# A change to a kernel

A Trainium2 kernel in Tile. Each change is traced through the code before it is run; then its result is given, and at the end why.

## The inputs

From the reference program:

~~~python
D_MODEL = 1024
BATCH = 1
SEQ = 1024
DEPTH = 2
EXPAND = 2
D_INNER = EXPAND * D_MODEL
N_MEM = 256
EPS = 1e-6
NEG = -1e30
BIG = 1e30
POOL_WINDOWS = (2, 4, 8, 16)
POOL_WIDTH = 3 * D_INNER // 8
POOL_GROUP = POOL_WIDTH // len(POOL_WINDOWS)
RET_HEADS = 4
RET_DK = 128
RET_DV = 192
RET_CHUNK = 128
ROPE_BASE = 10000.0
MEM_HEADS = 4
MEM_DH = 128
MEM_WIDTH = MEM_HEADS * MEM_DH
NSA_HEADS = 12
NSA_KV = 2
NSA_HPG = NSA_HEADS // NSA_KV
NSA_DH = 128
CMP_BLOCK = 32
CMP_STRIDE = 16
CMP_HIDDEN = 256
SLC_BLOCK = 64
SLC_TOPK = 8
WINDOW = 512
NSA_QBLOCK = 32
REL_BUCKETS = 32
REL_MAX_DIST = 128
EVEN_SPLITS = (POOL_WIDTH, RET_HEADS * RET_DK, RET_HEADS * RET_DK, RET_HEADS * RET_DV, MEM_WIDTH, D_INNER)
ODD_SPLITS = (NSA_HEADS * NSA_DH,) + (NSA_KV * NSA_DH,) * 6 + (3 * NSA_HEADS, MEM_WIDTH, D_INNER)
EVEN_COLS = sum(EVEN_SPLITS)
ODD_COLS = sum(ODD_SPLITS)
kernel_name = 'hybrid_pool_retention_nsa_memory'
_drawn_inputs = setup_inputs
def setup_inputs(seed: int = 0) -> dict:
    key = jax.random.key(seed)
    ks = jax.random.split(key, 20)
    n_even = (DEPTH + 1) // 2
    n_odd = DEPTH // 2
    def nrm(k, shape, scale):
        return scale * jax.random.normal(k, shape, jnp.float32)
    return {
        'x': nrm(ks[0], (BATCH, SEQ, D_MODEL), 1.0),
        'mem': nrm(ks[1], (BATCH, N_MEM, D_MODEL), 1.0),
        'norm_g': 1.0 + nrm(ks[2], (DEPTH, D_MODEL), 0.05),
        'final_g': 1.0 + nrm(ks[3], (D_MODEL,), 0.05),
        'mem_norm_g': 1.0 + nrm(ks[4], (D_MODEL,), 0.05),
        'rel_bias': nrm(ks[5], (REL_BUCKETS, NSA_HEADS), 0.5),
        'ev_w_in': nrm(ks[6], (n_even, D_MODEL, EVEN_COLS), D_MODEL ** -0.5),
        'ev_pool_w': nrm(ks[7], (n_even, len(POOL_WINDOWS), POOL_GROUP, POOL_GROUP), POOL_GROUP ** -0.5),
        'ev_pool_scale': 1.0 + nrm(ks[8], (n_even, POOL_WIDTH), 0.1),
        'ev_w_mem_kv': nrm(ks[9], (n_even, D_MODEL, 2 * MEM_WIDTH), D_MODEL ** -0.5),
        'ev_w_out': nrm(ks[10], (n_even, D_INNER, D_MODEL), D_INNER ** -0.5),
        'od_w_in': nrm(ks[11], (n_odd, D_MODEL, ODD_COLS), D_MODEL ** -0.5),
        'od_cmp_pe': nrm(ks[12], (n_odd, 2, CMP_BLOCK, NSA_DH), 0.1),
        'od_cmp_w1': nrm(ks[13], (n_odd, 2, CMP_BLOCK * NSA_DH, CMP_HIDDEN), (CMP_BLOCK * NSA_DH) ** -0.5),
        'od_cmp_b1': nrm(ks[14], (n_odd, 2, CMP_HIDDEN), 0.01),
        'od_cmp_w2': nrm(ks[15], (n_odd, 2, CMP_HIDDEN, NSA_DH), CMP_HIDDEN ** -0.5),
        'od_w_mem_kv': nrm(ks[16], (n_odd, D_MODEL, 2 * MEM_WIDTH), D_MODEL ** -0.5),
        'od_w_out': nrm(ks[17], (n_odd, D_INNER, D_MODEL), D_INNER ** -0.5),
    }
def setup_inputs(seed=0):
    import zlib
    import numpy as np
    out = dict(_drawn_inputs(seed))
    spreads = {}
    factors = {'mem_norm_g': 8.0, 'od_cmp_pe': 4.62, 'od_cmp_b1': 64.0, 'rel_bias': 5.909}
    for name, (base, spread) in spreads.items():
        noise = np.random.default_rng([zlib.crc32(name.encode()), seed]).standard_normal(out[name].shape)
        drawn = base * np.exp(spread * noise) if base else spread * noise
        out[name] = __import__('jax').numpy.asarray(drawn.astype(out[name].dtype))
    for name, factor in factors.items():
        out[name] = (out[name] * factor).astype(out[name].dtype)
    return out
~~~

## The kernel

This version passes the check below. Parts that the changes do not touch are left out, as marked.

~~~python
import math
from contextlib import ExitStack
import numpy as np
import concourse.bass as bass
import concourse.tile as tile
from concourse import mybir
F32 = mybir.dt.float32
F32R = mybir.dt.float32r
AF = mybir.ActivationFunctionType
OP = mybir.AluOpType
AX = mybir.AxisListType
PSUM = bass.MemoryType.PSUM
DRAM = bass.MemoryType.DRAM
D = 1024
T = 1024
HT = 512
NMEM = 256
EPS = 1e-6
NEG = -1e30
BIG = 1e30
LOW = -3e38
SCALE = 128.0 ** -0.5
RET_V = 192
NCMP = 63
# ... lines 25 to 31 stand in the diff
PW = 6
LOG_G = [math.log(1.0 - 2.0 ** (-5.0 - h)) for h in range(4)]
def net(tc, a, out, dbg=None):
    nc = tc.nc
    pe, act, dve, pool, sp = nc.tensor, nc.scalar, nc.vector, nc.gpsimd, nc.sync
    ctx = ExitStack()
    cst = ctx.enter_context(tc.tile_pool(name="cst", bufs=1))
    sm = ctx.enter_context(tc.tile_pool(name="sm", bufs=4))
    dr = ctx.enter_context(tc.tile_pool(name="dr", bufs=1, space=DRAM))
    tmp = ctx.enter_context(tc.tile_pool(name="tmp", bufs=1))
    cur = {}
    banks = {}
    def psum(name, **tags):
        old = cur.pop("cm", None)
        if old is not None:
            old.__exit__(None, None, None)
        cm = tc.tile_pool(name=name, bufs=1, space=PSUM, reuse_waits="tile")
# ... lines 49 to 52 left out
    def bank(tag, shape=(128, HT)):
        if tag not in banks:
            tag = ALIAS[tag]
        return cur["ps"].tile(list(shape), F32, name="ps_" + tag, tag=tag, bufs=banks[tag])
    def split(hi, lo, src, scale=None, eng=None):
# ... lines 58 to 71 left out
    def wraw(src, n=1024):
        r = cur["wp"].tile([128, cur["wn"]], F32, name="wr", tag="wr", bufs=cur["wr"])
        d = r[:, :n]
        sp.dma_start(d if len(src.shape) == 2 else d.rearrange("p (k m) -> p k m", k=src.shape[1]), src)
        return r
    def whl(src, eng=None):
        n = src.shape[-1]
        h = cur["wp"].tile([128, HT], F32R, name="wh", tag="wh", bufs=cur["wh"])
        l = cur["wp"].tile([128, HT], F32R, name="wl", tag="wl", bufs=cur["wh"])
        split(h[:, :n], l[:, :n], src, eng=eng)
        return h, l
    def wload(src, n=1024, eng=None):
        r = wraw(src, n)
        return [whl(r[:, i:min(n, i + HT)], eng) for i in range(0, n, HT)]
    def gemm(o, w, x, nk=8, c=128, start=True, stop=True, k0=0):
        for k in range(nk):
            e = (k0 + k) * c
            wh, wl = w[e // HT]
            e %= HT
            mm3(o, wh[:, e:e + c], wl[:, e:e + c], x[k][0], x[k][1],
                start and k == 0, stop and k == nk - 1)
    gains = cst.tile([128, 4, 8], F32, name="c_gains")
    sp.dma_start(gains, a["gains"])
    ones = cst.tile([128, 128], F32, name="ones")
# ... lines 96 to 99 left out
    def transpose(o, x, k=128):
        pe.transpose(o, x, ident[:k, :k])
    def add_square(acc, x, n, first, eng=None):
        if first:
            act.activation(acc, x, AF.Square)
        else:
            sq = tmp.tile([128, n], F32, name="sq", tag="uf", bufs=2)
            act.activation(sq, x, AF.Square)
            (eng or dve).tensor_tensor(acc, acc, sq, OP.add)
    def rstd_of(acc, n, keep=None):
        nt = n // 128
        ss = bank("t")
        for t in range(nt):
            pe.matmul(ss[:, t:t + 1], acc[:, t * 128:(t + 1) * 128], ones[:, 0:1], start=True, stop=True)
        return rstd_col(ss, nt, keep)
    def rstd_col(ss, nt, keep=None):
        rs = sm.tile([128, 4], F32, name="rs")
        dve.tensor_scalar(rs[:, :nt], ss[:, :nt], 1.0 / D, EPS, OP.mult, OP.add)
        rr = cst.tile([128, 4], F32, name="rrk" + keep) if keep else sm.tile([128, 4], F32, name="rr", bufs=2)
        pool.tensor_tensor(rr[:, :nt], rs[:, :nt], mhalf[:, :nt], OP.pow)
        return rr
    def spread(rr, n, raw=False, r=None):
        nt = n // 128
        rb = bank("t")
        dg = tmp.tile([128, nt, 128], F32, name="dg", tag="uf", bufs=2)
        for t in range(nt):
            dve.tensor_scalar(dg[:, t], ident, rr[:, t:t + 1], None, OP.mult)
            if raw:
                pe.matmul(rb[:, t * 128:(t + 1) * 128], ones, dg[:, t], start=True, stop=True)
        if raw:
            return rb
        pe.matmul(rb[:, :n], ones, dg.rearrange("p a b -> p (a b)"), start=True, stop=True)
        if r is None:
            r = cur["late"].tile([128, n], F32, name="rb", tag="rb")
        act.copy(r, rb[:, :n])
        return r
    def rstd_rows(acc, n, raw=False):
        rr = rstd_of(acc, n)
        return spread(rr, n, raw), rr
    U_ORDER = ("T3", "T1", "T2", "B22", "B21", "B11", "T4")
    def u_pool(uo, names=U_ORDER[:-1]):
        return {nm: [[uo.tile([128, HT], F32R, name=f"{nm}{k}{s}", tag=f"{nm}{k}{s}") for s in "hl"] for k in range(4)]
# ... lines 142 to 161 stand in the diff
                split(*U[("B11", "B21", "", "B22")[2 * f + k // 4]][k % 4], x[f][k])
    def u_sums(U, uo, x):
        for k in range(4):
            b11, b12, b22 = x[0][k], x[1][k], x[1][k + 4]
            dve.tensor_tensor(b11, b12, b11, OP.subtract)
            pool.tensor_tensor(b12, b22, b12, OP.subtract)
            dve.tensor_tensor(b22, b22, b11, OP.subtract)
            split(*U["T2"][k], b22)
        for k in range(4):
            split(*U["T3"][k], x[1][k], eng=(dve, pool)[k % 2])
        for k in range(4):
            split(*U["T1"][k], x[0][k], eng=(dve, pool)[k % 2])
        U["T4"] = u_late(uo)
        for k in range(4):
            pool.tensor_tensor(x[0][k + 4], x[0][k + 4], x[1][k + 4], OP.subtract)
            split(*U["T4"][k], x[0][k + 4])
    def product(o, w, x, start):
        for k in range(4):
# ... lines 180 to 186 stand in the diff
        S = [wp.tile([128, HT], F32, name=f"ws{i}", tag="ws", bufs=cur["ws"]) for i in range(4)]
        pool.tensor_tensor(S[0], rb[:, lo], rb[:, hi], OP.add)
# ... lines 189 to 197 stand in the diff
            return t
        def done(m, f, src, t):
            c = p_.tile([128, HT], F32, name="sc", tag="sc", bufs=cur["sc"])
            if scale == 1.0:
                dve.tensor_tensor(c, src, t, OP.add)
            else:
# ... lines 204 to 215 stand in the diff
        u3 = held(pa, "u3")
        pb = bank("b")
# ... lines 218 to 224 stand in the diff
            done(0, 1, pb, u2)
        pending.append(last)
    def flush():
# ... lines 228 to 238 stand in the diff
            x = r[:, (k % 4) * NMEM:(k % 4 + 1) * NMEM]
            s = slots[k // 2][k % 2]
            uh, ul = s[:, :NMEM], s[:, NMEM:]
            act.activation(uh, x, AF.Copy, scale=gains[:, 3, k:k + 1])
            dve.scalar_tensor_tensor(ul, x, gains[:, 3, k:k + 1], uh.bitcast(F32), OP.mult, OP.subtract)
            if first:
                add_square(acc, x, NMEM, k == 0)
# ... lines 246 to 251 stand in the diff
            gemm(o[:, :NMEM], w, u)
            if not memst:
                sp.dma_start(ident, a["ident"])
                memst["rr"] = rstd_of(acc, NMEM, "m")
                memst["rb"] = spread(memst["rr"], NMEM, r=cur["wp"].tile([128, NMEM], F32, name="mrb"))
# ... lines 257 to 262 stand in the diff
            for kk in range(2):
                k = 2 * c + kk
                for m in range(2):
                    mm3(o2[m], u[k][0][:, m * 128:(m + 1) * 128], u[k][1][:, m * 128:(m + 1) * 128],
                        w[kk][0], w[kk][1], k == 0, k == 7)
        for m in range(2):
# ... lines 269 to 275 stand in the diff
        t = p_.tile([128, 2, NMEM], F32, name="mkr", tag="xq", bufs=2)
        sp.dma_start(t[:, 0], kv[0][h])
        for m in range(2):
            sp.dma_start(t[:, 1, m * 128:(m + 1) * 128], kv[1][m][:, h * 128:(h + 1) * 128])
        split(mk[:, 0], mk[:, 1], t[:, 0])
        v = t[:, 1].rearrange("p (m d) -> p m d", m=2)
        split(mv[:, :, 0], mv[:, :, 1], v)
        return mk, mv
    def mem_att(x, mk, mv, p_, bufs=1, pbufs=2):
        qh = p_.tile([128, HT], F32R, name="xqh", tag="xqh", bufs=bufs)
        ql = p_.tile([128, HT], F32R, name="xql", tag="xql", bufs=bufs)
        split(qh, ql, x, SCALE)
        pr = p_.tile([128, 4, NMEM], F32, name="mp", tag="mp", bufs=bufs)
        for t2 in range(2):
            s = bank("s", (128, 2, NMEM))
# ... lines 291 to 293 left out
            mx = sm.tile([128, 2], F32, name="mmx")
# ... lines 295 to 315 left out
    def make_y(p_, src, s1, scal, tag=None, bufs=0):
        y = p_.tile([128, HT], F32, name="yf", tag=tag, bufs=bufs) if tag else s1
        dve.scalar_tensor_tensor(y, src, scal, s1, OP.mult, OP.mult)
        return y
    def split_y(p_, y, bufs, eng=None, tag="yhl"):
        yh = p_.tile([128, HT], F32R, name="yh", tag=tag, bufs=bufs)
        yl = p_.tile([128, HT], F32R, name="yl", tag=tag, bufs=bufs)
        split(yh, yl, y, eng=eng)
        return yh, yl
    def dram2(nm, n):
        return [[dr.tile([128, HT], F32, name=f"{nm}{k}_{f}") for f in range(2)] for k in range(n)]
    def fetch(p_, src, tag, bufs, name="zl"):
        t = p_.tile([128, HT], F32, name=name, tag=tag, bufs=bufs)
        sp.dma_start(t, src)
        return t
    def store(*dst):
        def sink(m, f, c, o, scale=1.0):
            if o is not None:
                act.activation(c, o, AF.Copy, scale=scale)
            sp.dma_start(dst[m][f], c)
        return sink
    def gate_sink(p_, *dst):
        def sink(m, f, c, o, scale=1.0):
            z = c if o is None else o
            th = p_.tile([128, HT], F32, name="th", tag="th", bufs=cur["th"])
            act.activation(th, z, AF.Tanh, scale=0.5)
# ... lines 342 to 348 stand in the diff
    cur["wp"] = wpx.enter_context(tc.tile_pool(name="wp", bufs=1, side="right"))
    cur.update(wn=1024, wr=2, wh=5, ws=4, hs=4, sc=3, th=1)
    psum("ps0", a=2, b=1, c=1, s=2, t=2)
    mkv = {}
# ... lines 353 to 454 stand in the diff
        sp.dma_start(corr, a["corr"])
        invw = pp.tile([128, 6], F32, name="c_invw")
        sp.dma_start(invw, a["invw"])
        psc = pp.tile([128, 6], F32, name="c_psc")
        sp.dma_start(psc, a["psc"])
        for hf in range(2):
            for p in range(2):
                pooled = []
                for j in range(3):
                    t = 3 * p + j
                    z = pp.tile([128, 16 + HT], F32, name="z", tag="z", bufs=2)
                    if hf == 0:
                        dve.memset(z[:, :16], 0.0)
                    else:
                        sp.dma_start(z[:, :16], zd["za"][t][0][:, HT - 16:])
                    sp.dma_start(z[:, 16:], zd["za"][t][hf])
                    w_of = {0: (1, 1), 1: (1, 2), 2: (2, 2), 3: (3, 3), 4: (3, 4), 5: (4, 4)}[t]
                    c = z
                    for lev in range(1, max(w_of) + 1):
                        nxt = pp.tile([128, 16 + HT], F32, name="sw", tag="sw", bufs=2)
                        d = 1 << (lev - 1)
                        lo = (2 << (lev - 1)) - 1
                        pool.tensor_tensor(nxt[:, lo:], c[:, lo:], c[:, lo - d:16 + HT - d], OP.add)
                        if lev > min(w_of):
                            pool.tensor_copy(nxt[0:64, 16:], c[0:64, 16:])
# ... lines 480 to 486 stand in the diff
                    split(ph, pl, pf)
                    pooled.append((ph, pl))
                w = wload(a["ev_pool"][p], 896)
                blk = 0
                for j in range(3):
                    f = 3 * p + j
                    ks = (0, 1) if j == 0 else (0, 1, 2) if j == 1 else (1, 2)
# ... lines 494 to 586 stand in the diff
        for ct in range(8):
            if ct == 0 and grp == 0:
                for m in range(4):
                    y = p_.tile([128, HT], F32, name="ymr", tag="ya", bufs=ya)
                    sp.dma_start(y, ymd[m][hf])
                    ys[12 + m] = y
            if ct == 0:
                yy = [split_y(p_, ys[f], 8) for f in order]
            w = wload(a["od_out"][grp, ct], 512, pool)
            o = bank("mm")
            gemm(o, w, yy, nk=4)
            xr = p_.tile([128, HT], F32, name="oxr", tag="xr", bufs=2)
            sp.dma_start(xr, (oacc[grp - 1] if grp else hd)[ct][hf])
            keep = grp == 3 and hf == 1
            t = p_.tile([128, HT], F32, name="oho", tag=f"Ps{ct % 4}" if keep else "ho", bufs=PB if keep else ho)
            dve.tensor_tensor(t, o, xr, OP.add)
            if grp < 3 or (ct < 4 and not keep):
                sp.dma_start(oacc[grp][ct][hf], t)
            if grp == 3:
                if ct == 0:
                    acc = cur["late"].tile([128, HT], F32, name="facc", tag="acc")
# ... lines 608 to 613 left out
        if grp == 3:
            rb, _ = rstd_rows(acc, HT, keep)
# ... lines 616 to 633 left out
    def rel_tables():
        with tc.tile_pool(name="rbp", bufs=1, reuse_waits="tile") as rbp:
# ... lines 636 to 655 left out
    def compress():
        with tc.tile_pool(name="cmpp", bufs=1, reuse_waits="tile") as cq:
# ... lines 658 to 708 left out
    def select():
        with tc.tile_pool(name="cp", bufs=1, reuse_waits="tile") as cp:
# ... lines 711 to 721 left out
            for g in range(2):
                imp = cp.tile([128, 8, 64], F32, name="imp", tag="imp", bufs=1)
                for hh in range(6):
# ... lines 725 to 727 left out
                    dst = bass.AP(tensor=B.tensor, offset=B.offset + 64, ap=[B.ap[0], [72, 7], [1, 15]])
# ... lines 729 to 736 left out
                    sc = cp.tile([128, 8, 64], F32, name="sc", tag="sc", bufs=1)
                    dve.tensor_tensor(sc, s, B, OP.add)
                    mx = sm.tile([128, 8], F32, name="cmx")
# ... lines 740 to 766 left out
                for i in range(4):
# ... lines 768 to 771 left out
                    dve.tensor_scalar(smask[g][:, i], s2, -2.9e38, NEG, OP.is_gt, OP.mult)
    def gates_in(p_):
        w = wload(a["od_gl"], 288)
        for f in range(2):
            o = bank("s")
            if f == 0:
                gemm(o[:36], w, U["B11"] + U["B21"], c=36)
            else:
                gemm(o[:36], w, U["B11"], nk=4, c=36, stop=False)
                gemm(o[:36], w, U["T1"], nk=4, c=36, start=False, stop=False)
                gemm(o[:36], w, U["B22"], nk=4, c=36, start=False, k0=4)
            gt = tmp.tile([36, HT], F32, name="gt", tag="uf", bufs=2)
            act.copy(gt, o[:36])
            b = bank("t", (128, 4, 36))
            for n in range(4):
                transpose(b[:, n], gt[:, n * 128:(n + 1) * 128], 36)
            act.activation(gts[:, 4 * f:4 * f + 4], b, AF.Tanh, scale=0.5)
# ... lines 789 to 809 stand in the diff
        for i in (12, 14):
            gate_pair(i)
        proj_pair("ks", 0)
        with tc.tile_pool(name="mx1", bufs=1, reuse_waits="tile") as mp_:
            g = mem_heads(mp_, "od", zo["xq"], sgd, ymd)
            for nm in ("kw", "vs", "vw", 0, 2, 4, 6, 8, 10):
                next(g, None)
                if isinstance(nm, str):
                    proj_pair(nm, 0)
                else:
                    gate_pair(nm)
            flush()
            drain(g)
    uox.close()
    wpx.close()
    psum("ps4", mm=2, s=2, t=3, o=1)
    kvp = ctx.enter_context(tc.tile_pool(name="kvp", bufs=1, reuse_waits="tile"))
    at0 = ctx.enter_context(tc.tile_pool(name="at0", bufs=1, reuse_waits="tile"))
# ... lines 828 to 832 left out
            KT[br, g] = [kvp.tile([128, T], F32R, name=f"k{br}{g}{x}") for x in "hl"]
            VN[br, g] = [kvp.tile([128, 8, 128], F32R, name=f"v{br}{g}{x}") for x in "hl"]
# ... lines 835 to 852 left out
    with ExitStack() as oc:
        at = oc.enter_context(tc.tile_pool(name="at", bufs=1, reuse_waits="tile"))
        cur["wp"] = oc.enter_context(tc.tile_pool(name="wp2", bufs=1, side="right", reuse_waits="tile"))
        cur.update(wn=512, wr=2, wh=2)
        def scores(hf, h, res):
# ... lines 858 to 860 left out
            src = frd[h]
# ... lines 862 to 989 left out
        ys = [{}, {}]
# ... lines 991 to 1001 left out
        for n, (hf, h) in enumerate(units):
# ... lines 1003 to 1070 left out
        cur = tp // 64
# ... lines 1072 to 1083 left out
    def cols(w, lo, n, width=128):
# ... lines 1085 to 1091 left out
    ev, od = g["ev_w_in"][0], g["od_w_in"][0]
    for nm, n in (("za", 6), ("q", 4), ("k", 4), ("v", 6), ("xq", 4), ("gate", 16)):
        a["ev_" + nm] = cols(ev, EV[nm], n)
    for nm, n in (("q", 12), ("kc", 2), ("vc", 2), ("ks", 2), ("vs", 2), ("kw", 2), ("vw", 2), ("xq", 4), ("gate", 16)):
        a["od_" + nm] = cols(od, OD[nm], n)
    a["od_gl"] = cols(od, OD["gl"], 1, 36)[0]
    for pre in ("ev", "od"):
# ... lines 1099 to 1115 left out
        for j, ks in enumerate(((0, 1), (0, 1, 2), (1, 2))):
# ... lines 1117 to 1140 left out
~~~

## The check

Each version is built for the chip and then run in the instruction-level simulator with its race detector on. The run must end, and the outputs must be finite and agree with the reference within bounds. A version can fail by a data race, a semaphore race, a deadlock, NaN or inf, wrong values, a read of memory that it has not written, or a refusal by the build. The simulator fills memory that was never written with NaN and refuses most reads of bytes that still belong to an earlier tile. Tile gives a tile its slot at its first write; tiles of one tag take their slots in the order in which the code first writes them, while other ready work may be reordered; a deadlock over slots is found when the kernel is built.

## Change 1, to the kernel above

~~~diff
--- before.py
+++ after.py
@@ -25,7 +25,7 @@
 POOL_WINDOWS = (2, 4, 8, 16)
 EV = dict(za=0, q=768, k=1280, v=1792, xq=2560, gate=3072)
 OD = dict(q=0, kc=1536, vc=1792, ks=2048, vs=2304, kw=2560, vw=2816, gl=3072, xq=3108, gate=3620)
-EV_ORDER = ((12, 13, 14, 15, 6, 7, 8, 9), (10, 11, 0, 1, 2, 3, 4, 5))
+EV_ORDER = ((12, 13, 14, 15, 0, 1, 2, 3), (4, 5, 6, 7, 8, 9, 10, 11))
 HO = 4
 ALIAS = dict(mm="s", o="s")
 PB = 2
@@ -142,20 +142,8 @@
                 for nm in names}
     def u_late(uo):
         return [[uo.tile([128, HT], F32R, name=f"T4{k}{s}", tag=f"T4{k}{s}") for s in "hl"] for k in range(4)]
-    def u_half(U, p_, x, src, gi, f, rr=None):
-        for k in range(8):
-            x[f][k] = p_.tile([128, HT], F32, name=f"x{f}{k}")
-            sp.dma_start(x[f][k], src[k])
-        if rr is None:
-            ss = bank("t")
-            for k in range(8):
-                sq = tmp.tile([128, HT], F32, name="sq", tag="uf", bufs=2)
-                act.activation(sq, x[f][k], AF.Square)
-                for t in range(4):
-                    pe.matmul(ss[:, t:t + 1], sq[:, t * 128:(t + 1) * 128], ones[:, 0:1],
-                              start=k == 0 and t == 0, stop=k == 7, skip_group_check=True)
-            rr = rstd_col(ss, 4)
-        rb = spread(rr, HT, r=p_.tile([128, HT], F32, name="rb", tag="rb", bufs=2))
+    def u_half(U, x, gi, f, rr, rb):
+        rb = spread(rr, HT, r=rb)
         for k in range(8):
             dve.scalar_tensor_tensor(x[f][k], x[f][k], gains[:, gi, k:k + 1], rb, OP.mult, OP.mult)
             if f == 0 or k >= 4:
@@ -180,7 +168,23 @@
             c = slice(k * 128, (k + 1) * 128)
             mm3(o, w[0][:, c], w[1][:, c], x[k][0], x[k][1], start and k == 0, k == 3, not start)
     pending = []
-    def strassen(U, sa, sb, sink, p_, scale=1.0):
+    def early(U, sa, sink, hold, out_t, scale=1.0):
+        ra = wraw(sa)
+        pa = bank("a")
+        product(pa, whl(ra[:, :HT], pool), U["B11"], True)
+        t = hold()
+        act.activation(t, pa, AF.Copy, scale=scale)
+        pc = bank("c")
+        product(pc, whl(ra[:, HT:], pool), U["B21"], True)
+        d = dr.tile([128, HT], F32, name=f"p1d{len(kept)}")
+        kept.append(d)
+        sp.dma_start(d, t)
+        c = out_t()
+        dve.scalar_tensor_tensor(c, pc, scale, t, OP.mult, OP.add)
+        sink(0, 0, c, None)
+        return d
+    kept = []
+    def strassen(U, sa, sb, sink, p_, scale=1.0, p1d=None):
         wp = cur["wp"]
         ra, rb = wraw(sa), wraw(sb)
         lo, hi = slice(0, HT), slice(HT, 1024)
@@ -189,9 +193,13 @@
         pool.tensor_tensor(S[1], S[0], ra[:, lo], OP.subtract)
         pool.tensor_tensor(S[2], ra[:, lo], rb[:, lo], OP.subtract)
         pool.tensor_tensor(S[3], ra[:, hi], S[1], OP.subtract)
+        def hold(nm):
+            return p_.tile([128, HT], F32, name=nm, tag="hs", bufs=cur["hs"])
         def held(src, nm):
-            t = p_.tile([128, HT], F32, name=nm, tag="hs", bufs=cur["hs"])
-            if scale == 1.0:
+            t = hold(nm)
+            if p1d is not None:
+                dve.scalar_tensor_tensor(t, src, scale, p1, OP.mult, OP.add)
+            elif scale == 1.0:
                 act.copy(t, src)
             else:
                 act.activation(t, src, AF.Copy, scale=scale)
@@ -204,12 +212,16 @@
                 dve.scalar_tensor_tensor(c, src, scale, t, OP.mult, OP.add)
             sink(m, f, c, None)
         pa = bank("a")
-        product(pa, whl(ra[:, lo]), U["B11"], True)
-        p1 = held(pa, "p1")
-        pc = bank("c")
-        product(pc, whl(ra[:, hi], pool), U["B21"], True)
-        done(0, 0, pc, p1)
-        product(pa, whl(S[1]), U["T2"], False)
+        if p1d is None:
+            product(pa, whl(ra[:, lo]), U["B11"], True)
+            p1 = held(pa, "p1")
+            pc = bank("c")
+            product(pc, whl(ra[:, hi], pool), U["B21"], True)
+            done(0, 0, pc, p1)
+        else:
+            p1 = hold("p1")
+            sp.dma_start(p1, p1d)
+        product(pa, whl(S[1]), U["T2"], p1d is not None)
         u2 = held(pa, "u2")
         flush()
         product(pa, whl(S[2]), U["T3"], False)
@@ -218,7 +230,10 @@
         product(pb, whl(S[0]), U["T1"], True)
         done(1, 1, pb, u3)
         product(pa, whl(rb[:, hi], pool), U["T4"], False)
-        sink(1, 0, p_.tile([128, HT], F32, name="sc", tag="sc", bufs=cur["sc"]), pa, scale)
+        if p1d is None:
+            sink(1, 0, p_.tile([128, HT], F32, name="sc", tag="sc", bufs=cur["sc"]), pa, scale)
+        else:
+            done(1, 0, pa, p1)
         s4 = whl(S[3])
         def last():
             product(pb, s4, U["B22"], False)
@@ -228,11 +243,9 @@
         while pending:
             pending.pop(0)()
     memst = {}
-    def mem_kv(pre, p_, slots):
+    def mem_kv(pre, acc, slots):
         u = []
         first = not memst
-        if first:
-            acc = p_.tile([128, NMEM], F32, name="macc")
         for k in range(8):
             if k % 4 == 0:
                 r = wraw(a["memT"][k:k + 4].rearrange("k p m -> p k m"))
@@ -246,6 +259,7 @@
             u.append((uh, ul))
         kd = [dr.tile([128, NMEM], F32, name=f"{pre}mkd{h}") for h in range(4)]
         vd = [dr.tile([128, HT], F32, name=f"{pre}mvd{m}") for m in range(2)]
+        mkv[pre] = kd, vd
         for h in range(4):
             w = wload(a[pre + "_mk"][h])
             o = bank("s")
@@ -257,6 +271,7 @@
             t = tmp.tile([128, HT], F32, name="mkx", tag="uf", bufs=2)
             dve.tensor_tensor(t[:, :NMEM], o[:, :NMEM], memst["rb"], OP.mult)
             sp.dma_start(kd[h], t[:, :NMEM])
+        yield
         o2 = [bank("s"), bank("s")]
         for c in range(4):
             w = wload(a[pre + "_mv"][c])
@@ -269,7 +284,7 @@
             t = tmp.tile([128, HT], F32, name="mvx", tag="uf", bufs=2)
             act.activation(t, o2[m], AF.Copy, scale=memst["rr"][:, m:m + 1])
             sp.dma_start(vd[m], t)
-        return kd, vd
+        yield
     def load_mkv(kv, h, p_, bufs):
         mk = p_.tile([128, 2, NMEM], F32R, name="mk", tag="mk", bufs=bufs)
         mv = p_.tile([128, 2, 2, 128], F32R, name="mv", tag="mv", bufs=bufs)
@@ -342,7 +357,6 @@
             dve.scalar_tensor_tensor(c, th, 1.0, z, OP.add, OP.mult)
             sp.dma_start(dst[m][f], c)
         return sink
-    hp_ = dram2("hp", 8)
     hd = dram2("hd", 8)
     zd = {nm: dram2("z" + nm, n) for nm, n in (("za", 6), ("q", 4), ("k", 4), ("v", 6), ("xq", 4), ("gate", 16))}
     wpx = ExitStack()
@@ -353,102 +367,107 @@
     yd = dram2("ye", 16)
     uox = ExitStack()
     uo = uox.enter_context(tc.tile_pool(name="uo0", bufs=1, side="right", reuse_waits="tile"))
-    with tc.tile_pool(name="up0", bufs=1, reuse_waits="tile") as p_:
-        U = u_pool(uo)
-        mkv["ev"] = mem_kv("ev", p_, u_late(uo))
-        x = [{}, {}]
-        for f in range(2):
-            u_half(U, p_, x, [a["xT"][k][:, f * HT:(f + 1) * HT] for k in range(8)], 0, f)
-        u_sums(U, uo, x)
-    def gate_of(p_, f, hf, tag="s1", bufs=1):
-        return fetch(p_, zd["gate"][f][hf], tag, bufs, "s1")
-    def keep_y(f, hf, y):
-        sp.dma_start(yd[f][hf], y)
+    stx = ExitStack()
+    st = stx.enter_context(tc.tile_pool(name="st0", bufs=1, reuse_waits="tile"))
+    mixd = dram2("mx", 16)
+    def wtile(nm):
+        return cur["wp"].tile([128, HT], F32, name=nm, tag="ws", bufs=cur["ws"])
     def mem_heads(p_, pre, xq, gate, dst, bufs=1, pbufs=1):
         for h in range(4):
             mk, mv = load_mkv(mkv[pre], h, p_, 1)
             for f in range(2):
                 o = mem_att(fetch(p_, xq[h][f], "xq", 2), mk, mv, p_, bufs, pbufs)
-                s1 = fetch(p_, gate[12 + h][f], "xq", 2, "s1")
-                sp.dma_start(dst[h][f], make_y(p_, o, s1, 0.5))
+                if gate is None:
+                    y = p_.tile([128, HT], F32, name="mo", tag="xq", bufs=2)
+                    act.copy(y, o)
+                else:
+                    y = make_y(p_, o, fetch(p_, gate[12 + h][f], "xq", 2, "s1"), 0.5)
+                sp.dma_start(dst[h][f], y)
                 yield
     def retention(rp):
+        def slot(i, shape=(128, HT), nm=None):
+            return rp.tile(list(shape), F32, name=nm or f"rt{i}", tag=f"f{i}")
         rv = rp.tile([128, 8], F32, name="c_rv")
         sp.dma_start(rv, a["rv"])
         for p in range(2):
             retm = rp.tile([128, 2, 128], F32, name="retm", tag="retm")
             sp.dma_start(retm, a["retm"][:, 2 * p:2 * p + 2])
-            R = [None] * 2
+            R = [slot(9 + hh, (128, 2, RET_V), f"R{hh}") for hh in range(2)]
+            nr = [0, 0]
             for hf in range(2):
-                rope = rp.tile([128, 2, HT], F32, name="rope", tag="rope")
-                sp.dma_start(rope, a["rope"][:, :, hf * HT:(hf + 1) * HT])
-                vn = rp.tile([128, 4, 384], F32, name="vn", tag="vn")
+                rope = [slot(j, nm="rope") for j in range(2)]
+                for j in range(2):
+                    sp.dma_start(rope[j], a["rope"][:, j, hf * HT:(hf + 1) * HT])
+                vn = rp.tile([128, 4, 384], F32, name="vn", tag="g0")
                 for j in range(3):
-                    vt = fetch(rp, zd["v"][3 * p + j][hf], "rA", 2)
+                    vt = slot(2 + j % 2, nm="vt")
+                    sp.dma_start(vt, zd["v"][3 * p + j][hf])
                     b = bank("t", (128, 4, 128))
                     for n in range(4):
                         transpose(b[:, n], vt[:, n * 128:(n + 1) * 128])
                     act.copy(vn[:, :, j * 128:(j + 1) * 128], b)
-                rns = [rp.tile([128, 384], F32, name=f"rn{n}", tag=f"rn{n}") for n in range(4)]
+                rn = rp.tile([128, 4, 384], F32, name="rn", tag="g1")
                 yield
                 for hh in range(2):
                     h = 2 * p + hh
                     rots = []
                     for nm in ("q", "k"):
-                        A = fetch(rp, zd[nm][h][hf], "rA", 2)
-                        B = rp.tile([128, HT], F32, name="rB", tag="rB", bufs=1)
-                        r = rp.tile([128, HT], F32, name="rot" + nm, tag="rot" + nm, bufs=1)
-                        dve.tensor_tensor(r, A, rope[:, 0], OP.mult)
-                        dve.tensor_tensor(B[0:64], A[64:128], rope[64:128, 1], OP.mult)
-                        dve.tensor_tensor(B[64:128], A[0:64], rope[0:64, 1], OP.mult)
+                        A = slot(2 + (nm == "k"), nm="rA")
+                        sp.dma_start(A, zd[nm][h][hf])
+                        B = slot(4, nm="rB")
+                        r = slot(5 + (nm == "k"), nm="rot" + nm)
+                        dve.tensor_tensor(r, A, rope[0], OP.mult)
+                        dve.tensor_tensor(B[0:64], A[64:128], rope[1][64:128], OP.mult)
+                        dve.tensor_tensor(B[64:128], A[0:64], rope[1][0:64], OP.mult)
                         pool.tensor_tensor(r, r, B, OP.add)
                         rots.append(r)
                     qT, kT = rots
                     b = bank("t", (128, 4, 128))
                     for n in range(4):
                         transpose(b[:, n], kT[:, n * 128:(n + 1) * 128])
-                    kn = rp.tile([128, 4, 128], F32, name="kn", tag="kn")
+                    kn = slot(7, (128, 4, 128), "kn")
                     act.activation(kn, b, AF.Copy, scale=rv[:, h:h + 1])
                     b = bank("s", (128, 4, 128))
                     for n in range(4):
                         c = slice(n * 128, (n + 1) * 128)
                         pe.matmul(b[:, n], kT[:, c], qT[:, c], start=True, stop=True)
-                    am = rp.tile([128, 4, 128], F32, name="am", tag="am")
+                    am = slot(8, (128, 4, 128), "am")
                     dve.tensor_tensor(am, b, retm[:, hh][:, None, :].to_broadcast([128, 4, 128]), OP.mult)
                     vs_ = slice(hh * RET_V, (hh + 1) * RET_V)
                     for n in range(4):
                         o = bank("s")
                         c = slice(n * 128, (n + 1) * 128)
-                        pe.matmul(o[:, :RET_V], am[:, n], vn[:, n, vs_], start=True, stop=R[hh] is None)
-                        if R[hh] is not None:
-                            pe.matmul(o[:, :RET_V], qT[:, c], R[hh], start=False, stop=True)
+                        old = R[hh][:, nr[hh] % 2]
+                        pe.matmul(o[:, :RET_V], am[:, n], vn[:, n, vs_], start=True, stop=nr[hh] == 0)
+                        if nr[hh]:
+                            pe.matmul(o[:, :RET_V], qT[:, c], old, start=False, stop=True)
                         if not (hf == 1 and n == 3):
                             kv = bank("t")
                             pe.matmul(kv[:, :RET_V], kn[:, n], vn[:, n, vs_], start=True, stop=True)
-                            Rn = rp.tile([128, RET_V], F32, name=f"R{hh}", tag=f"R{hh}", bufs=2)
-                            if R[hh] is None:
+                            nr[hh] += 1
+                            Rn = R[hh][:, nr[hh] % 2]
+                            if nr[hh] == 1:
                                 act.copy(Rn, kv[:, :RET_V])
                             else:
-                                dve.scalar_tensor_tensor(Rn, R[hh], math.exp(LOG_G[h] * 128), kv[:, :RET_V],
+                                dve.scalar_tensor_tensor(Rn, old, math.exp(LOG_G[h] * 128), kv[:, :RET_V],
                                                          OP.mult, OP.add)
-                            R[hh] = Rn
-                        st = sm.tile([128, 6], F32, name="st")
+                        st_ = sm.tile([128, 6], F32, name="st")
                         ag = sm.tile([128, 2], F32, name="ag")
-                        dve.bn_stats(st, o[:, :RET_V])
-                        dve.bn_aggr(ag, st)
+                        dve.bn_stats(st_, o[:, :RET_V])
+                        dve.bn_aggr(ag, st_)
                         vv = sm.tile([128, 1], F32, name="vv")
                         dve.tensor_tensor(vv, ag[:, 1:2], rv[:, 4 + h:5 + h], OP.add)
                         rr = sm.tile([128, 1], F32, name="lr")
                         pool.tensor_tensor(rr, vv, mhalf[:, :1], OP.pow)
-                        dve.tensor_scalar(rns[n][:, vs_], o[:, :RET_V], ag[:, 0:1], rr, OP.subtract, OP.mult)
+                        dve.tensor_scalar(rn[:, n, vs_], o[:, :RET_V], ag[:, 0:1], rr, OP.subtract, OP.mult)
                     yield
                 for j in range(3):
-                    f = 6 + 3 * p + j
-                    s1 = gate_of(rp, f, hf, "rA", 2)
                     b = bank("t")
                     for n in range(4):
-                        transpose(b[:, n * 128:(n + 1) * 128], rns[n][:, j * 128:(j + 1) * 128])
-                    keep_y(f, hf, make_y(rp, b, s1, 0.5))
+                        transpose(b[:, n * 128:(n + 1) * 128], rn[:, n, j * 128:(j + 1) * 128])
+                    t = slot(2 + j % 2, nm="ro")
+                    act.copy(t, b)
+                    sp.dma_start(mixd[6 + 3 * p + j][hf], t)
                 yield
     def pooling(pp):
         corr = pp.tile([128, 6, 16], F32, name="c_corr")
@@ -480,7 +499,7 @@
                         c = nxt
                     if hf == 0:
                         dve.tensor_tensor(c[:, 16:32], c[:, 16:32], corr[:, t], OP.mult)
-                    pf = tmp.tile([128, HT], F32, name="pf", tag="uf", bufs=2)
+                    pf = pp.tile([128, HT], F32, name="pf", tag="pf", bufs=1)
                     dve.scalar_tensor_tensor(pf, c[:, 16:], invw[:, t:t + 1], z[:, 16:], OP.mult, OP.subtract)
                     ph = pp.tile([128, HT], F32R, name="pfh", tag="pfh", bufs=3)
                     pl = pp.tile([128, HT], F32R, name="pfl", tag="pfl", bufs=3)
@@ -494,93 +513,166 @@
                     o = bank("s")
                     gemm(o, w, [pooled[k] for k in ks], nk=len(ks), k0=blk)
                     blk += len(ks)
-                    pa = pp.tile([128, HT], F32, name="pa", tag="pa", bufs=1)
+                    pa = pp.tile([128, HT], F32, name="pa", tag="pa", bufs=2)
                     act.activation(pa, o, AF.Copy, scale=psc[:, f:f + 1])
-                    keep_y(f, hf, make_y(pp, pa, gate_of(pp, f, hf), 0.5))
+                    sp.dma_start(mixd[f][hf], pa)
                 yield
     def drain(g):
         for _ in g:
             pass
-    with tc.tile_pool(name="st0", bufs=1, reuse_waits="tile") as p_:
-        def ev_pair(nm, i):
-            sa, sb = a["ev_" + nm][i], a["ev_" + nm][i + 1]
-            d0, d1 = zd[nm][i], zd[nm][i + 1]
-            strassen(U, sa, sb, gate_sink(p_, d0, d1) if nm == "gate" else store(d0, d1), p_)
-        for nm, i in (("xq", 0), ("xq", 2), ("gate", 12), ("gate", 14), ("v", 0)):
+    def mix_sink(i):
+        def sink(m, f, c, o, scale=1.0):
+            z = c if o is None else o
+            th = st.tile([128, HT], F32, name="th", tag="th", bufs=cur["th"])
+            act.activation(th, z, AF.Tanh, scale=0.5)
+            dve.scalar_tensor_tensor(c, th, 1.0, z, OP.add, OP.mult)
+            dve.scalar_tensor_tensor(c, c, 0.5, fetch(tmp, mixd[i + m][f], "uf", 2, "mix"), OP.mult, OP.mult)
+            sp.dma_start(yd[i + m][f], c)
+        return sink
+    def ev_pair(nm, i, p1d=None):
+        strassen(U, a["ev_" + nm][i], a["ev_" + nm][i + 1],
+                 mix_sink(i) if nm == "gate" else store(zd[nm][i], zd[nm][i + 1]), st, p1d=p1d)
+    ahead = [("xq", 0), ("xq", 2), ("za", 0), ("za", 2), ("za", 4), ("v", 0)]
+    kd = {}
+    with tc.tile_pool(name="up0", bufs=1, reuse_waits="tile") as p_:
+        U = u_pool(uo)
+        mem = mem_kv("ev", wtile("macc")[:, :NMEM], u_late(uo))
+        next(mem)
+        x = [{}, {}]
+        for f in range(2):
+            acc = wtile("xacc")
+            for k in range(8):
+                x[f][k] = p_.tile([128, HT], F32, name=f"x{f}{k}")
+                sp.dma_start(x[f][k], a["xT"][k][:, f * HT:(f + 1) * HT])
+                add_square(acc, x[f][k], HT, k == 0, (dve, pool)[f])
+            u_half(U, x, 0, f, rstd_of(acc, HT), wtile("rb"))
+            if f == 0:
+                drain(mem)
+                for nm, i in ahead:
+                    kd[nm, i] = early(U, a["ev_" + nm][i], store(zd[nm][i], zd[nm][i + 1]),
+                                      lambda: st.tile([128, HT], F32, name="p1", tag="hs", bufs=cur["hs"]),
+                                      lambda: st.tile([128, HT], F32, name="sc", tag="sc", bufs=cur["sc"]))
+        u_sums(U, uo, x)
+    for nm, i in ahead[:2]:
+        ev_pair(nm, i, kd[nm, i])
+    with tc.tile_pool(name="mx0", bufs=1, reuse_waits="tile") as mp_:
+        flush_at = ahead[2:]
+        g = mem_heads(mp_, "ev", zd["xq"], None, mixd[12:])
+        for n, (nm, i) in enumerate(flush_at):
+            ev_pair(nm, i, kd[nm, i])
+            next(g)
+            next(g)
+        drain(g)
+    with tc.tile_pool(name="pp", bufs=1, reuse_waits="tile") as pp:
+        g = pooling(pp)
+        for nm, i in (("v", 2), ("v", 4), ("q", 0), ("k", 0)):
             ev_pair(nm, i)
-        with tc.tile_pool(name="mx0", bufs=1, reuse_waits="tile") as mp_:
-            g = mem_heads(mp_, "ev", zd["xq"], zd["gate"], [yd[12 + h] for h in range(4)])
-            for nm, i in (("v", 2), ("v", 4), ("q", 0), ("k", 0), ("gate", 6), ("gate", 8)):
-                next(g, None)
-                ev_pair(nm, i)
-            drain(g)
-        ev_pair("q", 2)
-        with tc.tile_pool(name="rp0", bufs=1, reuse_waits="tile") as rp:
-            g = retention(rp)
-            next(g, None)
-            for nm, i in (("k", 2), ("gate", 10), ("za", 0), ("za", 2), ("za", 4), ("gate", 0), ("gate", 2), ("gate", 4)):
-                next(g, None)
-                ev_pair(nm, i)
-                next(g, None)
-            flush()
-            drain(g)
+            next(g)
+        drain(g)
+    fxx = ExitStack()
+    fx = fxx.enter_context(tc.tile_pool(name="fx", bufs=1, reuse_waits="tile"))
+    g = retention(fx)
+    for nm, i in (("q", 2), ("k", 2), ("gate", 0), ("gate", 2), ("gate", 4), ("gate", 12), ("gate", 14)):
+        ev_pair(nm, i)
+        next(g)
+        next(g)
+    drain(g)
+    def halves(t):
+        return [t[:, j] for j in range(3)]
+    def y_in(hl, src):
+        h, l = hl
+        sp.dma_start(l.bitcast(F32), src)
+        act.copy(h, l.bitcast(F32))
+        dve.tensor_tensor(l, l.bitcast(F32), h.bitcast(F32), OP.subtract)
+        return hl
+    ev_pair("gate", 6)
+    cells = [fx.tile([128, HT], F32R, name=f"yA{i}", tag=f"f{i}") for i in range(10)]
+    cells += halves(fx.tile([128, 3, HT], F32R, name="yA10", tag="g0"))
+    cells += halves(fx.tile([128, 3, HT], F32R, name="yA13", tag="g1"))
+    yA0 = [y_in((cells[2 * k], cells[2 * k + 1]), yd[EV_ORDER[0][k]][0]) for k in range(8)]
+    ev_pair("gate", 8)
+    ev_pair("gate", 10)
+    flush()
     uox.close()
+    uox = ExitStack()
+    uo = uox.enter_context(tc.tile_pool(name="uoA", bufs=1, side="right", reuse_waits="tile"))
+    U = u_pool(uo, ("B11", "B21"))
+    tags = ["hs"] * 4 + ["sc"] * 3 + ["th"]
+    X = [[st.tile([128, HT], F32, name=f"h0{k}", tag=tags[k], bufs=cur[tags[k]]) for k in range(8)], None]
     rh = []
-    upx = ExitStack()
-    up = upx.enter_context(tc.tile_pool(name="up1", bufs=1, reuse_waits="tile"))
-    X = [{}, {}]
-    with ExitStack() as ec:
-        ep = ec.enter_context(tc.tile_pool(name="ep", bufs=1, reuse_waits="tile"))
-        def out_tile(ct, hf, w, ys, first):
-            o = bank("a")
-            gemm(o, w, ys)
-            xr = fetch(ep, a["xT"][ct][:, hf * HT:(hf + 1) * HT] if first else hp_[ct][hf], "xr", 2, "xr")
-            dve.tensor_tensor(xr, o, xr, OP.add)
-            sp.dma_start((hp_ if first else hd)[ct][hf], xr)
-            return xr
-        with tc.tile_pool(name="g0", bufs=1, side="right", reuse_waits="tile") as gp:
-            with tc.tile_pool(name="pp", bufs=1, side="right", reuse_waits="tile") as pp:
-                g = pooling(pp)
-                ys = [[split_y(gp, fetch(tmp, yd[f][hf], "uf", 2, "yr"), 32) for f in EV_ORDER[0]] for hf in range(2)]
-                for ct in range(8):
-                    w = wload(a["ev_out"][0, ct])
-                    for hf in range(2):
-                        out_tile(ct, hf, w, ys[hf], True)
-                    if ct % 2 == 0:
-                        next(g, None)
-                drain(g)
-        uox = ExitStack()
-        uo = uox.enter_context(tc.tile_pool(name="uoA", bufs=1, side="right", reuse_waits="tile"))
-        U = u_pool(uo, ("B11", "B21"))
+    with tc.tile_pool(name="yq", bufs=1, side="right", reuse_waits="tile") as yq:
+        def y_group(grp, hf, tag):
+            return [y_in([yq.tile([128, HT], F32R, name=f"y{x}", tag=f"{tag}{k}{x}") for x in "hl"],
+                         yd[EV_ORDER[grp][k]][hf]) for k in range(8)]
+        def y_out(ct, hf, o, acc):
+            x = X[hf][ct]
+            dve.tensor_tensor(x, o, x, OP.add)
+            sp.dma_start(hd[ct][hf], x)
+            sq = tmp.tile([128, HT], F32, name="sq", tag="uf", bufs=2)
+            if ct == 0:
+                act.activation(acc, x, AF.Square)
+            else:
+                act.activation(sq, x, AF.Square)
+                pool.tensor_tensor(acc, acc, sq, OP.add)
+        yB = y_group(1, 0, "B")
+        yA1 = None
         for hf in range(2):
-            ys = [split_y(ep, fetch(tmp, yd[f][hf], "uf", 2, "yr"), 16) for f in EV_ORDER[1]]
-            acc = ep.tile([128, HT], F32, name="hacc", tag="hacc", bufs=1)
+            if hf:
+                X[1] = [fx.tile([128, HT], F32, name=f"h1{k}", tag=f"f{k}") for k in range(8)]
+                yB = y_group(1, 1, "B")
+            ys = [yA1 if hf else yA0, yB]
+            acc = wtile("hacc")
             for ct in range(8):
-                t = out_tile(ct, hf, wload(a["ev_out"][1, ct]), ys, False)
-                add_square(acc, t, HT, ct == 0, pool)
+                sp.dma_start(X[hf][ct], a["xT"][ct][:, hf * HT:(hf + 1) * HT])
+            o = {}
+            for grp in range(2):
+                for ct in range(4):
+                    if grp == 0:
+                        o[ct] = bank("aabc"[ct])
+                    gemm(o[ct], wload(a["ev_out"][grp, ct]), ys[grp], start=grp == 0, stop=grp == 1)
+                    if grp:
+                        y_out(ct, hf, o[ct], acc)
+            for ct in range(4, 8):
+                o = bank("aabc"[ct - 4])
+                for grp in range(2):
+                    gemm(o, wload(a["ev_out"][grp, ct]), ys[grp], start=grp == 0, stop=grp == 1)
+                y_out(ct, hf, o, acc)
+                if not hf and ct == 5:
+                    yA1 = y_group(0, 1, "A")
             rh.append(rstd_of(acc, HT, str(hf)))
             if hf == 0:
-                u_half(U, up, X, [hd[k][0] for k in range(8)], 1, 0, rh[0])
+                u_half(U, X, 1, 0, rh[0], wtile("rb"))
     uo = uox.enter_context(tc.tile_pool(name="uo1", bufs=1, side="right", reuse_waits="tile"))
     U.update(u_pool(uo, ("T3", "T1", "T2", "B22")))
-    mkv["od"] = mem_kv("od", None, u_late(uo))
-    u_half(U, up, X, [hd[k][1] for k in range(8)], 1, 1, rh[1])
+    drain(mem_kv("od", None, u_late(uo)))
+    qd = dram2("qd", 12)
+    zo = {nm: dram2("o" + nm, n)
+          for nm, n in (("kc", 2), ("vc", 2), ("ks", 2), ("vs", 2), ("kw", 2), ("vw", 2), ("xq", 4))}
+    def od_dst(nm, i):
+        d = qd if nm == "q" else zo[nm]
+        return store(d[i], d[i + 1]), SCALE if nm == "q" else 1.0
+    kd = {}
+    ahead = [("kc", 0), ("vc", 0), ("q", 0), ("q", 2), ("q", 4), ("q", 6)]
+    for n, (nm, i) in enumerate(ahead):
+        sink, sc_ = od_dst(nm, i)
+        kd[nm, i] = early(U, a["od_" + nm][i], sink,
+                          lambda: fx.tile([128, HT], F32, name="p1", tag=f"f{8 + n % 2}"),
+                          lambda: fx.tile([128, HT], F32, name="sc", tag=("f10", "g0", "g1")[n % 3]), sc_)
+    u_half(U, X, 1, 1, rh[1], wtile("rb"))
     u_sums(U, uo, X)
-    upx.close()
+    fxx.close()
+    stx.close()
     kvs = ctx.enter_context(tc.tile_pool(name="kvs", bufs=1, reuse_waits="tile"))
     gts = kvs.tile([128, 8, 36], F32, name="gts")
     kcT = kvs.tile([128, 2, 64], F32, name="kcmpT")
     vc = [[kvs.tile([64, 128], F32R, name=f"vc{g}{x}") for x in "hl"] for g in range(2)]
     smask = [kvs.tile([128, 4, 16], F32, name=f"smask{g}") for g in range(2)]
     Gs = kvs.tile([128, 15, 12], F32, name="Gs")
-    qd = dram2("qd", 12)
     sgd = dram2("sgd", 16)
     pcd = [[dr.tile([128, 256], F32, name=f"pcd{h}_{f}") for f in range(2)] for h in range(12)]
     ymd = dram2("ymd", 4)
     oacc = [dram2(f"oa{x}_", 8) for x in range(4)]
     frd = dr.tile([12, 128, 383], F32, name="frd")
-    zo = {nm: dram2("o" + nm, n)
-          for nm, n in (("kc", 2), ("vc", 2), ("ks", 2), ("vs", 2), ("kw", 2), ("vw", 2), ("xq", 4))}
     def od_out(p_, hf, ys, grp, order, ho=HO, ya=5):
         hs = []
         yy = []
@@ -789,21 +881,21 @@
             dve.tensor_scalar(gts[:, 4 * f:4 * f + 4], gts[:, 4 * f:4 * f + 4], 0.5, 0.5, OP.mult, OP.add)
     cur.update(hs=4, sc=3, th=1)
     with tc.tile_pool(name="st1", bufs=1, reuse_waits="tile") as p_:
-        def proj_pair(nm, i, scale=1.0):
-            d = qd if nm == "q" else zo[nm]
-            strassen(U, a["od_" + nm][i], a["od_" + nm][i + 1], store(d[i], d[i + 1]), p_, scale)
+        def proj_pair(nm, i):
+            sink, sc_ = od_dst(nm, i)
+            strassen(U, a["od_" + nm][i], a["od_" + nm][i + 1], sink, p_, sc_, kd.get((nm, i)))
         def gate_pair(i):
             strassen(U, a["od_gate"][i], a["od_gate"][i + 1], gate_sink(p_, sgd[i], sgd[i + 1]), p_)
         proj_pair("kc", 0)
         proj_pair("vc", 0)
-        proj_pair("q", 0, SCALE)
+        proj_pair("q", 0)
         rel_tables()
-        proj_pair("q", 2, SCALE)
+        proj_pair("q", 2)
         compress()
-        proj_pair("q", 4, SCALE)
+        proj_pair("q", 4)
         gates_in(p_)
         for i in (6, 8, 10):
-            proj_pair("q", i, SCALE)
+            proj_pair("q", i)
         proj_pair("xq", 0)
         select()
         proj_pair("xq", 2)
~~~

### Trace

1. Hunks in order.
 - `EV_ORDER` is regrouped.
 - `u_half` loses its loads and squares and takes `rr` and `rb`.
 - `early` computes P1 ahead, parks it in DRAM `p1d{n}` and sinks block (0,0); banks a, c.
 - `strassen` takes `p1d`; `held`, the first products and the (1,0) sink branch on it.
 - `mem_kv` becomes a generator and takes `acc`.
 - `hp_` goes; `mixd`, `wtile` (tag ws) and pool `st` appear.
 - `mem_heads`, `retention` (tags f0..f10, g0, g1) and `pooling` write `mixd`.
 - `mix_sink` multiplies the gate in. The schedule, the output projection (yA0, yB, yA1, banks "aabc") and odd-layer `early` calls are rewritten. `proj_pair` uses `kd`.

2. `EV_ORDER`: 12-15, 0-3, then 4-11 covers 0 to 15 once. The host packing of `ev_out` lies in left-out lines, so whether it follows the constant cannot be seen. The old code also indexed `EV_ORDER` beside `a["ev_out"][grp, ct]`, with the same (8, 8) split.

3. Algebra of `strassen` with `p1d`. Formerly pa held P1, then P1+S1·T2, and so on. Now `product(pa, whl(S[1]), U["T2"], p1d is not None)` starts pa afresh, so pa = S1·T2, and `held` gives scale·pa + p1. After S2·T3 the same line gives u3 = p1 + scale·(both). The last T4 product leaves pa lacking P1, and `done(1, 0, pa, p1)` adds it. Is P1 scaled twice for q? `early` stores `t` already scaled, and `done` scales only `src`. The `sink` then gets `o` as None, so it does not scale. For q8 and q10 `kd.get` gives None and the old branch runs unchanged.

4. Slots of hs (4). Pairs write p1, u2, u3. Pair 1's u2 is held until `last` reads it, while its p1 and u3 are last read by `done(1,0)` and `done(1,1)`, so pair 2's p1 and u2 find two of the four slots. `flush()` stands between u2 and u3, so `last` is traced before the first write of u3. Pair 3 goes alike. No cycle forms.

5. `early` in the even layer runs after `u_half` with f=0, which fills B11 (k<4) and B21 (k>=4). It reads those two only. Six calls write hs and sc tiles of `st`, each released by its DMA or its DVE read. Banks a (2) and c (1) are freed by ACT's read of `pa` and the DVE's read of `pc`. The DVE takes one PSUM input, `pc`.

6. `mem_kv`: `next(mem)` runs through the four K heads, sets `memst` and loads `ident` before `spread` needs it. The rest runs at f=0 by `drain(mem)`. Its `u` slots are T4 tiles, allocated again only in `u_sums`, after the drain. `macc` in ws dies in the first part. For "od", `acc` is None but `first` is false. ws order is macc, xacc, rb, xacc, then rb in macc's slot, already free.

7. Data order for the heads. `ev_pair("za",0)` flushes xq2's pending half before the first `next(g)`. Four pairs times two nexts meet the eight yields. Pooling begins after v2; za4's pending half was flushed in v0. Four yields meet four nexts.

8. Retention: 16 yields, 14 nexts, then the drain. Trip 1 follows q2, which flushes k0. Steps 9 and later (p=1) follow gate 4, and k2's last was flushed in gate 0. R: at n=0 nr=0, `old` is half 0 and unread; nr becomes 1 and half 1 is written. At n=1 `old` is half 1 and half 0 is written. At hf=1, n=3 the last state is read and nothing is written. So no unwritten half is read. `rope[1][64:128]` and `A[64:128]` start in one quadrant.

9. `mix_sink`: gates 0-4 read pooled `mixd[0..5]`, gates 12 and 14 read `mixd[12..15]`, gates 6-10 read 6..11 after `drain(g)`. The product (tanh+1)·z·0.5·mix equals the former `make_y` with 0.5.

10. yA0 reads `yd[12..15, 0..3][0]`. Gate 14's pending block is (0,1), so it concerns half 1, and it is flushed in gate 6 anyway. yB and yA1 come after `flush()`, with gates 8 and 10 done. The cells reuse f0..f9, g0, g1: 10+3+3 = 16 tiles, matching 8 pairs.

11. `y_in` sends fp32 bytes into `l.bitcast(F32)`, so the sync-queue DMA does not cast; the Trainium skill says casts belong to GpSimd's queue. h is then rounded by ACT, and l is overwritten as F32R by the DVE before any matmul. Might a builder rule object that an F32R tile had an F32 writer? The Trainium skill does not say; the last writer is the F32R one. A small risk stays.

12. Output: o[0..3] take a, a, b, c, four separate banks, with `start` on group 0 and `stop` on group 1. ct 4..7 reuse each bank after `y_out` has read it. X[0] takes hs×4, sc×3, th: eight slots, idle in `st` until it closes. X[1] takes f0..f7 after all of yA0's matmuls at hf=0. The odd `early` calls use f8, f9, f10, g0, g1, disjoint from X[1]. The lambdas read `n` at once, in the same trip. `u_half` f=1 fills B22 from `uo1`, then `u_sums` runs before both pools close in LIFO order.

13. Space in bytes. Retention phase and odd `early` phase: seven U groups 114688; wp 8192+20480+8192+1024 = 37888; st 16384; tmp 4096; fx 11·2048+2·6144+1024+32 = 35872. Sum 208928. The usable space is about 208 KiB, leaving about 3,900 for `cst` and `sm`. `cst` shows gains 128, ones 512, ident about 512 and a few 16-byte columns, near 1.3 KB. `sm` holds columns of at most 32 bytes as far as printed, four each but for `rr` with two; 18 tags give about 2.4 KB. That seems to fit with about 0.2 KB over. The old retention pool was 34848, so growth is 1024. The up0 phase: 114688+37888+16384+4096+32768 = 205824, less. The y phase has 32768+65536 in place of 114688, less again.

14. Removed names: `hp_`, `gate_of`, `keep_y`, `upx`, `out_tile` appear in no printed later line; `od_out` reads `hd`, which is still written by `y_out`. In-place `u_half` on X follows the store to `hd`, and Tile orders that WAR.

15. Weighing: no fault was found. The nearest dangers are the space total of step 13 and the F32 writer of step 11, both build refusals, then the unseen `ev_out` packing. The riskiest new access is the P1 reload, closed by `sp.dma_start(d, t)` in `early` standing before `sp.dma_start(p1, p1d)`, a DRAM tile that Tile tracks. The forecast is a pass.

Verdict before the run: it passes the check (chance of passing: 75 in 100).

### Result

The version passed the check. It also gave the right result on a Trainium2 chip.

## Why change 1 passed

A near version produced NaN or inf:

~~~text
NonfiniteError: oxq0_0_7642 has 65536 nan elements, 100%
~~~

From that version to this one:

~~~diff
--- before.py
+++ after.py
@@ -652,4 +652,5 @@
         d = qd if nm == "q" else zo[nm]
         return store(d[i], d[i + 1]), SCALE if nm == "q" else 1.0
+    kd = {}
     ahead = [("kc", 0), ("vc", 0), ("q", 0), ("q", 2), ("q", 4), ("q", 6)]
     for n, (nm, i) in enumerate(ahead):
~~~

The weak point is the key under which a parked P1 is found. The even layer fills `kd` with `("xq", 0)`, `("xq", 2)`, three `za` pairs and `("v", 0)`. The odd layer later calls `proj_pair("xq", 0)` and `proj_pair("xq", 2)`, which look up `kd.get((nm, i))` with the same keys. The second `kd = {}` empties the table, so both lookups give None. The branch `if p1d is None:` then forms P1 and runs `done(0, 0, pc, p1)`.

The near version lacks only that line. The lookup returns the even layer's DRAM tile, the `else` branch loads it, and block (0,0) is skipped on the assumption that `early` has sunk it. For odd `xq` no `early` ran, so `zo["xq"][0][0]` gets no writer. The message fits exactly: `oxq0_0_7642` is that tile, and 128 × 512 = 65536 elements, 100%, are the simulator's fill for unwritten memory. By the code, the other three blocks would also be built on the wrong P1; no message shows that.

The rule comes from the code: a pair may pass `p1d` only if `early` ran for that pair in that layer. The q pairs meet it for 0, 2, 4 and 6; 8 and 10 find no entry.

The trace in hindsight. The pass was reached by checking the algebra, slots, order and space, with step 3 the nearest to the real risk: it shows that `early`'s block and the `p1d` branch agree, and that q8 and q10 get None. It does not ask what odd `xq` finds under keys that the even layer also used, so the line that matters is never quoted. Step 15 names the reload but closes it by store-before-load, which a stale entry also satisfies.

The result settles, for this build, the F32 writer of step 11 and the space of step 13, whose `sm` share was a guess; 208928 and 34848 recount correctly. Step 2 rested on left-out packing lines; the correct result shows that they agree with the new `EV_ORDER`.

To carry over. When a change lets a routine skip work because a table holds an earlier result, list every later lookup key and check that each hit was stored for that same layer and that its skipped output was really written.
